# A change to a kernel

A Trainium2 kernel in Tile. Each change is traced through the code before it is run; then its result is given, and at the end why.

## The inputs

From the reference program:

~~~python
D_MODEL = 1024
BATCH = 1
SEQ = 256
DEPTH = 1
GRID_W = 64
CTX_LEN = 256
ATTN_WIDTH = 512
N_HEADS = 8
N_KV_HEADS = 2
HEAD_DIM = ATTN_WIDTH // N_HEADS
KV_REP = N_HEADS // N_KV_HEADS
KV_WIDTH = N_KV_HEADS * HEAD_DIM
CONV_WIDTH = D_MODEL - ATTN_WIDTH
CONV_HEADS = 8
CONV_K = 3
MIX_WIDTH = ATTN_WIDTH + CONV_WIDTH
IN_COLS = ATTN_WIDTH + 2 * KV_WIDTH + 3 * CONV_WIDTH
ROPE_THETA = 10000.0
ROPE_AXIS_DIM = HEAD_DIM // 2
ROPE_FREQS = ROPE_AXIS_DIM // 2
Q_BLOCK = 128
N_GROUPS = 4
EXPERTS_PER_GROUP = 8
N_EXPERTS = N_GROUPS * EXPERTS_PER_GROUP
TOP_K = 2
D_EXPERT = 768
MOE_BLOCK = 128
N_MOD = 6
EPS = 1e-6
N_META = 16
CHUNK = 128
PAD = CHUNK - N_META
RET_HEADS = 4
RET_DK = D_MODEL // RET_HEADS
RET_DV = 2 * RET_DK
SB_HEADS = D_MODEL // 64
SB_DH = 64
D_FF = -(-8 * D_MODEL // (3 * 256)) * 256
ROPE_BASE = 10000.0
NORM_EPS = 1e-6
GN_EPS = 1e-5
PROJ_WIDTH = sum(PROJ_SPLIT)
_drawn_inputs = setup_inputs
def setup_inputs(seed=0):
    out = dict(first_inputs(seed))
    for name, value in second_inputs(seed + 1).items():
        if name != "x":
            out[name + "_2"] = value
    return out
def setup_inputs(seed=0):
    import zlib
    import numpy as np
    out = dict(_drawn_inputs(seed))
    spreads = {}
    factors = {'norm1_g': 3.33,
     'q_norm_g': 8.0,
     'k_norm_g': 6.264,
     'attn_out_g': 4.248,
     'conv_out_g': 7.474,
     'norm2_g': 3.214,
     'norm_mix_post_2': 3.342,
     'norm_ffn_pre_2': 3.456,
     'norm_ffn_post_2': 4.617}
    for name, (base, spread) in spreads.items():
        noise = np.random.default_rng([zlib.crc32(name.encode()), seed]).standard_normal(out[name].shape)
        drawn = base * np.exp(spread * noise) if base else spread * noise
        out[name] = __import__('jax').numpy.asarray(drawn.astype(out[name].dtype))
    for name, factor in factors.items():
        out[name] = (out[name] * factor).astype(out[name].dtype)
    return out
~~~

## The kernel

This version passes the check below. Parts that the changes do not touch are left out, as marked.

~~~python
import math
from contextlib import ExitStack
import numpy as np
import concourse.bass as bass
import concourse.tile as tile
from concourse import mybir
from concourse._compat import with_exitstack
F32 = mybir.dt.float32
F32R = mybir.dt.float32r
BF = mybir.dt.bfloat16
AF = mybir.ActivationFunctionType
ALU = mybir.AluOpType
AX = mybir.AxisListType
PSUM = bass.MemoryType.PSUM
D = 1024
NE = 32
DE = 768
CAP = 32
EPS = 1e-6
GN_EPS = 1e-5
PIECE = 1536
FK = 2
FD = 0
YB = 1
HLB = 3
KP = 2
@with_exitstack
def block_pair_kernel(ctx: ExitStack, tc: tile.TileContext, A, out, dbg=None, stop=None):
    nc = tc.nc
    V, S, T, SP = nc.vector, nc.scalar, nc.tensor, nc.sync
    dbg = dbg or {}
    def dump(name, ap):
        if name in dbg:
            SP.dma_start(dbg[name], ap)
    const = ctx.enter_context(tc.tile_pool(name="const", bufs=1))
    mid_stack = ctx.enter_context(ExitStack())
    raw = ctx.enter_context(tc.tile_pool(name="raw", bufs=3))
    hlp = [None]
    cnt = [0]
    def nm(s):
        cnt[0] += 1
        return f"{s}_{cnt[0]}"
    def load_raw(src, n):
        t = raw.tile([128, 6144], F32, tag="raw", name=nm("raw"))
        SP.dma_start(t[:, :n], src)
        return t[:, :n]
    def split_w(ap, shape):
        n = int(np.prod(shape))
        h = hlp[0].tile([128, PIECE], F32R, tag="wh", name=nm("wh"))
        l = hlp[0].tile([128, PIECE], F32R, tag="wl", name=nm("wl"))
        pat = {1: "p (a) -> p a", 2: "p (a b) -> p a b"}[len(shape)]
        kw = {"a": shape[0]} if len(shape) == 2 else {}
        hv = h[:, :n].rearrange(pat, **kw) if len(shape) == 2 else h[:, :n]
        lv = l[:, :n].rearrange(pat, **kw) if len(shape) == 2 else l[:, :n]
        S.activation(hv, ap, AF.Copy)
        V.tensor_sub(lv, ap, hv)
        return hv, lv
    def const_load(name, shape, src=None, eng=None, pool=None):
        t = (pool or const).tile(shape, F32, tag=name, name=name, bufs=1)
        (eng or SP).dma_start(t, src if src is not None else A[name])
        return t
    def bcast_row(ap, n):
        return bass.AP(tensor=ap.tensor, offset=ap.offset, ap=[[0, 128], [1, n]])
    def rms_scale(pool, ss, m, n, P=128, eps=EPS):
        bf = 1 if m > 64 else 2
        v = pool.tile([P, m], F32, tag=f"rms_v{m}", name=nm("rv"), bufs=bf)
        r = pool.tile([P, m], F32, tag=f"rms_r{m}", name=nm("rr"), bufs=bf)
        t = pool.tile([P, m], F32, tag=f"rms_t{m}", name=nm("rt"), bufs=bf)
# ... lines 69 to 80 left out
    x_sb = const.tile([128, 2, D], F32, tag="x_sb", name="x_sb")
    mod_order = [0, 1, 2, 3]
    mid = mid_stack.enter_context(tc.tile_pool(name="mid", bufs=1, side="right"))
    AS = mid.tile([128, 2, D], F32, tag="AS", name="AS")
    ss2 = mid.tile([128, 2], F32, tag="ss2", name="ss2")
    A2b, sh2b = AS[:, 0], AS[:, 1]
    with ExitStack() as p1:
        big = p1.enter_context(tc.tile_pool(name="big", bufs=1, side="right"))
        sm = p1.enter_context(tc.tile_pool(name="sm", bufs=2, side="right"))
        hlp[0] = p1.enter_context(tc.tile_pool(name="hl1", bufs=2, side="right"))
        pacc = p1.enter_context(tc.tile_pool(name="pacc", bufs=2, space=PSUM))
        ptr = p1.enter_context(tc.tile_pool(name="ptr", bufs=2, space=PSUM))
        pms = p1.enter_context(tc.tile_pool(name="pms", bufs=2, space=PSUM))
        sc = sm.tile([128, 8, 2], F32, tag="sc", name="sc")
# ... lines 95 to 98 left out
        cst = const.tile([128, 8, 4], F32R, tag="cst", name="cst")
        S.activation(cst[:, :, 0:2], sc, AF.Copy)
        V.tensor_sub(cst[:, :, 2:4], sc, cst[:, :, 0:2])
        def mod_chunk(ci):
            rt = load_raw(A["w_mod"][ci], 4096)
            ps = pacc.tile([128, 512], F32, tag="pacc", name=nm("pm"))
# ... lines 105 to 110 left out
            m5 = sm.tile([5, 512], F32, tag="m5", name=nm("m5"), bufs=1)
# ... lines 112 to 114 left out
        def mod_bcast(ci, dst):
            m5 = mod_chunk(ci)
            pb = pms.tile([128, 512], F32, tag="pms", name=nm("pb"))
            T.matmul(pb, sel5[:, 2:130], m5, start=True, stop=True)
            return pb
        xnT = {}
        def norm_T(src, name, keep=None):
            dst = big.tile([128, 8, 256], F32, tag="T8", name="T" + name, bufs=2)
            for t in range(2):
                if keep is not None:
                    xt = keep[:, t, :]
                else:
                    xt = sm.tile([128, D], F32, tag="tokc", name=nm("tokc"), bufs=1)
                SP.dma_start(xt, src[t * 128:(t + 1) * 128, :])
                xn = sm.tile([128, D], F32, tag="xn", name=nm("xn"), bufs=1)
                ss = sm.tile([128, 1], F32, tag="ss", name=nm("ss"))
# ... lines 131 to 134 left out
                for g in range(2):
                    pt = ptr.tile([128, 4, 128], F32, tag="ptr", name=nm("pt"))
# ... lines 137 to 142 left out
        pcol = pms.tile([128, 16, 2], F32, tag="pcol", name="pcol", bufs=1)
# ... lines 144 to 148 left out
        cols = sm.tile([128, 16, 2], F32, tag="cols", name="cols", bufs=1)
# ... lines 150 to 153 left out
        for i, name in enumerate(("x", "c")):
            h = big.tile([128, 8, 256], F32R, tag="H" + name, name="H" + name)
            l = big.tile([128, 8, 256], F32R, tag="L" + name, name="L" + name)
# ... lines 157 to 166 left out
        qk_ps = [pacc.tile([128, 512], F32, tag="pacc", name=nm("pq")) for _ in range(2)]
        kv_ps = [pms.tile([128, 256], F32, tag="pms", name=nm("pkv")) for _ in range(2)]
        kvc_ps = [ptr.tile([128, 256], F32, tag="ptr", name=nm("pkc")) for _ in range(2)]
# ... lines 170 to 186 left out
        qs = big.tile([128, 2, 512], F32, tag="qs", name="qs")
        ks = big.tile([128, 4, 128], F32, tag="ks", name="ks")
        vs = big.tile([128, 4, 128], F32, tag="vs", name="vs")
        ssq = sm.tile([128, 24], F32, tag="ssq", name="ssq")
# ... lines 191 to 196 left out
        sqt = sm.tile([128, 1024], F32, tag="xn", name="sqt", bufs=1)
        S.activation(sqt, qs.rearrange("p t c -> p (t c)"), AF.Square)
        V.tensor_reduce(ssq[:, 0:16], sqt.rearrange("p (h d) -> p h d", d=64), axis=AX.X, op=ALU.add)
        sqk = sm.tile([128, 512], F32, tag="ropt", name="sqk", bufs=1)
# ... lines 201 to 209 left out
        def rope(xt, t, n):
            tmp = sm.tile([128, 512], F32, tag="ropt", name=nm("ropt"), bufs=1)
# ... lines 212 to 222 left out
        kT = big.tile([128, 512], F32, tag="kT", name="kT")
        qT = big.tile([128, 4, 256], F32, tag="qT", name="qT")
        for t in range(2):
            rope(ks[:, 2 + t], t, 128)
        pt = ptr.tile([128, 4, 128], F32, tag="ptr", name=nm("pt"))
# ... lines 228 to 230 left out
        for t in range(2):
            rope(qs[:, t], t, 512)
            pt = ptr.tile([128, 4, 128], F32, tag="ptr", name=nm("pt"))
# ... lines 234 to 241 left out
        cv = big.tile([128, 4, 256], F32, tag="cv", name="cv")
        pr_c = pms.tile([8, 256], F32, tag="pcol", name="pr_c", bufs=1)
        vpad = sm.tile([128, 258], F32, tag="vpad", name="vpad", bufs=1)
        V.memset(vpad, 0.0)
        for i in range(2):
            rt = load_raw(A["w_in"][1 + i], 6144)
            rv = rt.rearrange("p (k n) -> p k n", k=8)
            for cb in range(2):
                pcs = []
                for w3 in range(3):
                    c0 = w3 * 256 + cb * 128
                    wh, wl = split_w(rv[:, :, c0:c0 + 128], (8, 128))
                    ps = pacc.tile([128, 256], F32, tag="pacc", name=nm("pc"))
# ... lines 255 to 258 left out
                    if w3 < 2:
                        sb = sm.tile([128, 256], F32, tag=f"cv{w3}", name=nm("cvs"), bufs=1)
# ... lines 261 to 267 left out
                y = sm.tile([128, 256], F32, tag="cvq", name=nm("cvy"), bufs=1)
# ... lines 269 to 272 left out
                sq = sm.tile([128, 256], F32, tag="cvq", name=nm("cvq"), bufs=1)
                S.activation(sq, cv[:, ch], AF.Square)
                T.matmul(pr_c, selh[:, ch], sq, start=(ch == 0), stop=(ch == 3))
        mH = big.tile([128, 8, 256], F32R, tag="Hc", name="mH")
        mL = big.tile([128, 8, 256], F32R, tag="Lc", name="mL")
        def head_norm(src, pr, g, b0):
            r = rms_scale(sm, pr, 256, 1, P=8)
            for b in range(4):
                pb = pms.tile([128, 256], F32, tag="pms", name=nm("pb"))
                T.matmul(pb, selhT[:, b], r, start=True, stop=True)
                V.scalar_tensor_tensor(src[:, b], src[:, b], g[:, b:b + 1], pb, op0=ALU.mult, op1=ALU.mult)
            S.activation(mH[:, b0:b0 + 4], src, AF.Copy)
            V.tensor_sub(mL[:, b0:b0 + 4], src, mH[:, b0:b0 + 4])
        head_norm(cv, pr_c, cog, 4)
        aT = big.tile([128, 4, 256], F32, tag="qs", name="aT")
        for g in range(2):
            gp = slice(g * 64, (g + 1) * 64)
            for t in range(2):
                PT = big.tile([128, 4, 4, 128], F32, tag="T8", name=nm("PT"), bufs=2)
                for i in range(4):
                    ps = pacc.tile([128, 512], F32, tag="pacc", name=nm("psc"))
                    T.matmul(ps, qT[gp, i, t * 128:(t + 1) * 128], kT[gp, :], start=True, stop=True)
                    mx = sm.tile([128, 1], F32, tag="mx", name=nm("mx"))
                    V.tensor_reduce(mx, ps, axis=AX.X, op=ALU.max)
                    V.tensor_scalar(mx, mx, -0.125, None, op0=ALU.mult)
                    Pm = sm.tile([128, 512], F32, tag="Pm", name=nm("Pm"))
                    sm_ = sm.tile([128, 1], F32, tag="smx", name=nm("smx"))
# ... lines 300 to 302 left out
                    pt = ptr.tile([128, 4, 128], F32, tag="ptr", name=nm("pt"))
# ... lines 304 to 309 left out
                po = pacc.tile([64, 4, 128], F32, tag="pacc", name=nm("po"))
# ... lines 311 to 314 left out
        pr_a = pms.tile([8, 256], F32, tag="pcol", name="pr_a", bufs=1)
        for b in range(4):
            sq = sm.tile([128, 256], F32, tag="cvq", name=nm("cvq"), bufs=1)
# ... lines 318 to 322 left out
        gt1b = big.tile([128, D], F32, tag="Lx", name="gt1b")
        n2g = sm.tile([128, D], F32, tag="tokc", name="n2g", bufs=1)
# ... lines 325 to 334 left out
        pss = [pacc.tile([128, 512], F32, tag="pacc", name=nm("pw")) for _ in range(2)] + \
              [ptr.tile([128, 512], F32, tag="ptr", name=nm("pw")) for _ in range(2)]
        for half, kb in ((0, 4), (1, 0)):
            rt = load_raw(A["w_out"][1 - half], 4096)
            for k in range(4):
                wh, wl = split_w(rt[:, k * 1024:(k + 1) * 1024], (1024,))
                first, last = (half == 0 and k == 0), (half == 1 and k == 3)
                for t in range(2):
                    tk = slice(t * 128, (t + 1) * 128)
# ... lines 344 to 347 left out
        for t in range(2):
            for n in range(2):
                cs = slice(n * 512, (n + 1) * 512)
                tm = sm.tile([128, 512], F32, tag="ropt", name=nm("tm"), bufs=1)
                V.tensor_mul(tm, pss[2 * t + n], gt1b[:, cs])
                V.tensor_add(x_sb[:, t, cs], x_sb[:, t, cs], tm)
            sq = sm.tile([128, D], F32, tag="xn", name=nm("sq"), bufs=1)
# ... lines 355 to 357 left out
    mo = moe_stack.enter_context(tc.tile_pool(name="mo", bufs=1))
    ps = moe_stack.enter_context(tc.tile_pool(name="ps", bufs=4, space=PSUM))
    def ps2(shape, dt=F32):
        n = int(np.prod(shape[1:]))
        t = ps.tile([128, 1024 * (1 if dt == F32 else 2)], dt, tag="ps", name=nm("ps"))
        v = t[:shape[0], :n]
        if len(shape) == 3:
            v = v.rearrange("p (a b) -> p a b", a=shape[1])
        return v
    xb = [mo.tile([128, 2, D], BF, tag=f"xb{i}", name=f"xb{i}") for i in range(3)]
    Pm = mo.tile([128, 2, NE, 2, CAP], BF, tag="Pm", name="P1h")
    wslot = mo.tile([128, NE // 2], F32, tag="wslot", name="wslot")
    W = mo.tile([128, 2, NE], F32, tag="W", name="W")
    W_over = mo.tile([128, 2, NE], F32, tag="W_over", name="W_over")
    cmax = mo.tile([128, 1], mybir.dt.int32, tag="cmax", name="cmax")
    idb = const.tile([128, 128], BF, tag="idb", name="idb")
    V.tensor_copy(idb, ident)
    with ExitStack() as rs:
        ro = rs.enter_context(tc.tile_pool(name="ro", bufs=1, side="right"))
# ... lines 377 to 380 left out
        tri = ro.tile([128, 128], BF, tag="tri", name="tri")
        trif = const_load("tri_lt", [128, 128], pool=ro)
        V.tensor_copy(tri, trif)
        oneb = ro.tile([128, 128], BF, tag="oneb", name="oneb")
        V.memset(oneb, 1.0)
        onef = ro.tile([128, 1], F32, tag="onef", name="onef")
        V.memset(onef, 1.0)
        hx2 = ro.tile([128, 2, D], F32, tag="hx2", name="hx2")
        res = ro.tile([128, 2, D], F32, tag="res", name="res")
        hx2T = ro.tile([128, 8, 256], F32, tag="hx2T", name="hx2T")
# ... lines 391 to 403 left out
        lgT = ro.tile([36, 256], F32, tag="lgT", name="lgT")
# ... lines 405 to 408 left out
        lg = ro.tile([128, 2, 36], F32, tag="lg", name="lg")
# ... lines 410 to 415 left out
        def small(shape, name, dt=F32):
            return ro.tile([128] + shape, dt, tag=name, name=name)
        def bc(ap, n):
            return ap[:, :, None].to_broadcast([128, 2, n])
        def first_max(vals, n, name, mx):
            V.tensor_reduce(mx, vals, axis=AX.X, op=ALU.max)
            eq = small([2, n], name + "q")
            V.tensor_tensor(eq, vals, bc(mx, n), op=ALU.is_ge)
            V.tensor_tensor(eq, eq, rev[:, None, 8 - n:].to_broadcast([128, 2, n]), op=ALU.mult)
            m2 = small([2], name + "m")
            V.tensor_reduce(m2, eq, axis=AX.X, op=ALU.max)
            oh = small([2, n], name + "o")
            V.tensor_tensor(oh, eq, bc(m2, n), op=ALU.is_equal)
            return oh
# ... lines 430 to 462 left out
        SEL = small([2, NE], "SEL")
# ... lines 464 to 467 left out
        rp = ps2([128, 3, NE])
        T.matmul(rp[:, 0], tri, SELb[:, 0], start=True, stop=True)
        T.matmul(rp[:, 1], oneb, SELb[:, 0], start=True, stop=False)
        T.matmul(rp[:, 1], tri, SELb[:, 1], start=False, stop=True)
        T.matmul(rp[:, 2], oneb, SELb[:, 0], start=True, stop=False)
        T.matmul(rp[:, 2], oneb, SELb[:, 1], start=False, stop=True)
        rank = small([2, NE], "rank")
        V.tensor_copy(rank, rp[:, 0:2])
        cm = small([1], "cm")
        V.tensor_reduce(cm, rp[:, 2], axis=AX.X, op=ALU.max)
        V.tensor_copy(cmax, cm)
        V.scalar_tensor_tensor(W_over, rank, float(CAP), W, op0=ALU.is_ge, op1=ALU.mult)
        rk2 = small([2, NE], "rk2")
        V.scalar_tensor_tensor(rk2, SEL, -4096.0, rank, op0=ALU.mult, op1=ALU.add)
        PW = res.rearrange("p t (e s) -> p t e s", e=NE)
        wp = ps2([128, NE // 2])
        for t in range(2):
            for d in range(2):
                V.tensor_tensor(Pm[:, t, :, d], iom[:, None, :].to_broadcast([128, NE, CAP]),
                                rk2[:, t, :, None].to_broadcast([128, NE, CAP]), op=ALU.is_equal)
            V.tensor_tensor(PW[:, t], Pm[:, t, :, 0], W[:, t, :, None].to_broadcast([128, NE, CAP]), op=ALU.mult)
        for e in range(NE):
            for d in range(2):
                for t in range(2):
                    T.matmul(wp[(e % 2) * 64 + d * 32:(e % 2) * 64 + d * 32 + 32, e // 2:e // 2 + 1],
                             PW[:, t, e], onef, start=(t == 0), stop=(t == 1),
                             tile_position=(0, (e % 2) * 64 + d * 32))
        V.tensor_copy(wslot, wp)
    mid_stack.close()
    dump("W", W)
    mw = moe_stack.enter_context(tc.tile_pool(name="mw", bufs=1, reuse_waits="tile"))
    hlp[0] = moe_stack.enter_context(tc.tile_pool(name="hl2", bufs=HLB, reuse_waits="tile"))
    acc = mw.tile([128, 2, D], F32, tag="acc", name="acc")
    gt2b = mw.tile([128, D], F32, tag="gt2b", name="gt2b")
    NK = 8 - FK
    X4s = [mw.tile([128, max(FK, 1), 2, 64], F32, tag=f"X4{i}", name=f"X4{i}") for i in range(2)]
    for i in range(2):
        V.memset(X4s[i], 0.0)
    def gather(p):
        px = ps2([128, 8, 64])
        for j in range(8):
            for t in range(2):
                for b in range(3):
                    xv = xb[b][:, t].rearrange("p (q j) -> p j q", j=8)
                    T.matmul(px[:, j], xv[:, j], Pm[:, t, 2 * p:2 * p + 2, 0, :],
                             start=(t == 0 and b == 0), stop=(t == 1 and b == 2))
        X = mw.tile([128, NK, 2, 64], F32R, tag="X", name=nm("X"), bufs=2)
        X4 = X4s[p % 2]
        pe = px.rearrange("p j (e s) -> p j e s", e=2)
        S.activation(X[:, :, :, 0:32], pe[:, 0:NK], AF.Copy)
        V.tensor_sub(X[:, :, :, 32:64], pe[:, 0:NK], X[:, :, :, 0:32])
        if FK:
            S.activation(X4[:, :, :, 0:32], pe[:, NK:8], AF.Copy)
        pst = ps2([128, 256], BF)
        for t in range(2):
            T.transpose(pst[:, t * 128:(t + 1) * 128],
                        Pm[:, t, 2 * p:2 * p + 2].rearrange("p e d s -> p (e d s)"), idb)
        ST = mw.tile([128, 256], F32R, tag="ST", name=nm("ST"), bufs=3)
        S.activation(ST, pst, AF.Copy)
        return X, X4, ST
    def expert_in(rt, XX, half, GU, which):
        X, X4, _ = XX
        po = ps2([64, 2, 512])
        rv = rt.rearrange("p (k n) -> p k n", k=8)
        for k in range(FK):
            for n in range(2):
                T.matmul(po[:, n, 0:384], X4[:, k, half, :], rv[:, NK + k, n * 384:(n + 1) * 384],
                         start=(k == 0), stop=False)
        for q in range(NK // KP):
            wh, wl = split_w(rv[:, KP * q:KP * q + KP], (KP, 768))
            for k in range(KP):
                kk = KP * q + k
                for w in (wh, wl):
                    for n in range(2):
                        T.matmul(po[:, n, 0:384], X[:, kk, half, :], w[:, k, n * 384:(n + 1) * 384],
                                 start=(kk == 0 and not FK and w is wh), stop=(kk == NK - 1 and w is wl))
        S.activation(GU[half * 64:half * 64 + 64, which].rearrange("p (n f) -> p n f", n=2), po[:, :, 0:384], AF.Copy)
    last_silu = [None]
    def expert_mid(GU):
        sums = []
        for which in range(2):
            gv = GU[:, which].rearrange("p (f b) -> p b f", b=6)
            pt = ps2([128, 6, 128])
            for b in range(6):
                T.transpose(pt[:, b], gv[:, b], ident)
            sv = mw.tile([128, 12, 32], F32, tag=f"sv{which}", name=nm("sv"), bufs=1 + which)
            V.tensor_reduce(sv, pt.rearrange("p b (e h s) -> p (b e) s h", e=2, h=2), axis=AX.X, op=ALU.add)
            sums.append(sv)
        sg, su = sums
        last_silu[0] = S.activation(sg, sg, AF.Silu)
        V.tensor_mul(su, sg, su)
        st = mw.tile([128, 12, 64], F32R, tag="st", name=nm("st"), bufs=2)
        S.activation(st[:, :, 0:32], su, AF.Copy)
        V.tensor_sub(st[:, :, 32:64], su, st[:, :, 0:32])
        return st, su
    def expert_out(rt, sts, half, yq):
        st, su = sts
        po = ps2([64, 2, 512])
        rv = rt.rearrange("p (b n) -> p b n", b=6)
        NB = 6 - FD
        for n in range(2):
            for g in range(0, NB, 3):
                gn = min(3, NB - g)
                wh, wl = split_w(rv[:, g:g + gn, n * 512:(n + 1) * 512], (gn, 512))
                for b in range(gn):
                    bb = g + b
                    for w in (wh, wl):
                        T.matmul(po[:, n], st[:, 2 * bb + half, :], w[:, b],
                                 start=(bb == 0 and w is wh), stop=(bb == NB - 1 and w is wl))
            for b in range(NB, 6):
                T.matmul(po[0:32, n], su[:, 2 * b + half, :], rv[:, b, n * 512:(n + 1) * 512],
                         start=False, stop=(b == 5), skip_group_check=True)
        S.activation(yq[half * 64:half * 64 + 64].rearrange("p (n f) -> p n f", n=2), po, AF.Copy)
    def scale_out(yq, p):
        yH = mw.tile([128, D], F32R, tag="yH", name=nm("yH"), bufs=YB)
        yL = mw.tile([128, D], F32R, tag="yL", name=nm("yL"), bufs=YB)
        S.activation(yH, yq, AF.Copy, scale=wslot[:, p:p + 1])
        V.scalar_tensor_tensor(yL, yq, wslot[:, p:p + 1], yH.bitcast(F32), op0=ALU.mult, op1=ALU.subtract)
        return yH, yL
    def scatter(ys, first):
        for t in range(2):
            po = ps2([128, 2, 512])
            for i, (ST, yH, yL) in enumerate(ys):
                for w in (yH, yL):
                    for n in range(2):
                        T.matmul(po[:, n], ST[:, t * 128:(t + 1) * 128], w[:, n * 512:(n + 1) * 512],
                                 start=(i == 0 and w is yH), stop=(i == len(ys) - 1 and w is yL))
            pf = po.rearrange("p n f -> p (n f)")
            if first:
                V.tensor_copy(acc[:, t], pf)
            else:
                V.tensor_add(acc[:, t], acc[:, t], pf)
    wg = A["w_gate"].rearrange("e (p j) f -> e p (j f)", j=8)
    wu = A["w_up"].rearrange("e (p j) f -> e p (j f)", j=8)
    wd = A["w_down"].rearrange("e (p b) n -> e p (b n)", b=6)
    NP = NE // 2
    chunks = []
    for p in range(NP + 1):
        for i in range(2):
            if p < NP:
                chunks += [wg[2 * p + i], wu[2 * p + i]]
            if p:
                chunks.append(wd[2 * p - 2 + i])
    ahead = []
    def next_load():
        return ahead.pop(0) if ahead else load_raw(chunks.pop(0), 6144)
    def over_capacity():
        xT = [mw.tile([128, 4, 256], F32, tag=tag, name="ov" + tag, bufs=YB) for tag in ("yH", "yL")]
        for t in range(2):
            x = mw.tile([128, D], F32, tag="yq", name=nm("ovr"))
            V.tensor_add(x, xb[0][:, t], xb[1][:, t])
            V.tensor_add(x, x, xb[2][:, t])
            xv = x.rearrange("p (q j) -> p j q", j=8)
            pt = ps2([128, 8, 128])
            for j in range(8):
                T.transpose(pt[:, j], xv[:, j], ident)
            for g in range(2):
                V.tensor_copy(xT[g][:, :, t * 128:(t + 1) * 128], pt[:, 4 * g:4 * g + 4])
        with tc.For_i(0, NE, 1) as e:
            wc = mw.tile([128, 2], F32, tag="wc", name="wc")
            V.tensor_copy(wc[:, :, None], W_over[:, :, bass.ds(e, 1)])
            hT = mw.tile([128, 6, 256], F32, tag="GU", name="ovh", bufs=2)
            for b in range(6):
                pg = []
                for w, tag in (("w_gate", "wh"), ("w_up", "wl")):
                    wt = hlp[0].tile([128, PIECE], F32, tag=tag, name=nm("ov" + tag))
                    wv = wt[:, :1024].rearrange("p (j f) -> p j f", j=8)
                    SP.dma_start(wv, A[w][bass.ds(e, 1), :, b * 128:(b + 1) * 128]
                                 .rearrange("o (p j) f -> p (o j) f", j=8))
                    po = ps2([128, 256])
                    for k in range(8):
                        T.matmul(po, wv[:, k], xT[k // 4][:, k % 4], start=(k == 0), stop=(k == 7))
                    pg.append(po)
                S.activation(hT[:, b], pg[0], AF.Silu)
                V.tensor_mul(hT[:, b], hT[:, b], pg[1])
            py = [ps2([128, 2, 512]) for _ in range(2)]
            for b in range(6):
                wt = hlp[0].tile([128, PIECE], F32, tag="wh" if b % 2 else "wl", name=nm("ovd"))
                SP.dma_start(wt[:, :D], A["w_down"][bass.ds(e, 1), b * 128:(b + 1) * 128, :]
                             .rearrange("o p n -> p (o n)"))
                for t in range(2):
                    for n in range(2):
                        T.matmul(py[t][:, n], hT[:, b, t * 128:(t + 1) * 128], wt[:, n * 512:(n + 1) * 512],
                                 start=(b == 0), stop=(b == 5))
            for t in range(2):
                V.scalar_tensor_tensor(acc[:, t], py[t].rearrange("p n f -> p (n f)"), wc[:, t:t + 1], acc[:, t],
                                       op0=ALU.mult, op1=ALU.add)
    nxt = gather(0)
    prev = None
    ys = []
    for p in range(NP + 1):
        XX = nxt
        if p < NP:
            GU = mw.tile([128, 2, DE], F32, tag="GU", name=nm("GU"), bufs=2)
        if prev:
            yq = mw.tile([128, D], F32, tag="yq", name=nm("yq"))
        for half in range(2):
            if p < NP:
                for which in range(2):
                    expert_in(next_load(), XX, half, GU, which)
            if half == 0 and p + 1 < NP:
                nxt = gather(p + 1)
            if prev:
                expert_out(next_load(), prev[0], half, yq)
        if prev:
            ys.append((prev[1],) + scale_out(yq, p - 1))
            if len(ys) == YB:
                scatter(ys, p == YB)
                ys = []
        if p < NP:
            prev = (expert_mid(GU), XX[2])
        if p == NP // 2:
            for _ in range(3):
                ahead.append(load_raw(chunks.pop(0), 6144))
            top = nc.values_load(cmax[0:1, 0:1], min_val=0, max_val=256)
            with tc.If(top > CAP):
                over_capacity()
    dump("moe", acc)
    for ci in range(2):
        cs = slice(ci * 512, (ci + 1) * 512)
        rt = load_raw(A["w_mod"][10 + ci], 4096)
        pm = ps2([4, 512])
        for q in range(4):
            h, l = split_w(rt[:, q * 1024:(q + 1) * 1024].rearrange("p (k n) -> p k n", k=2), (2, 512))
            for k in range(2):
                kk = 2 * q + k
                T.matmul(pm, cst[:, kk, :], h[:, k], start=(kk == 0), stop=False)
                T.matmul(pm, cst[:, kk, :], l[:, k], start=False, stop=(kk == 7))
        m5 = mw.tile([5, 512], F32, tag="m5", name=nm("m5"))
        SP.dma_start(m5[4:5, :], A["b_mod"][10 + ci:11 + ci, :])
        V.tensor_copy(m5[:4], pm)
        pb = ps2([128, 512])
        T.matmul(pb, sel5[:, 2:130], m5, start=True, stop=True)
        S.activation(gt2b[:, cs], pb, AF.Copy)
    for t in range(2):
        V.tensor_mul(acc[:, t], acc[:, t], gt2b)
        V.tensor_add(x_sb[:, t], x_sb[:, t], acc[:, t])
    moe_stack.close()
    with tc.issue_after(last_silu[0].ins):
        S.preload_act_table_set("natural_log_exp_and_others")
    s2 = ctx.enter_context(tc.tile_pool(name="s2", bufs=1, reuse_waits="tile"))
    hlp[0] = ctx.enter_context(tc.tile_pool(name="hl3", bufs=2, reuse_waits="tile"))
    pp_pool = ctx.enter_context(tc.tile_pool(name="pp", bufs=8, space=PSUM, reuse_waits="tile"))
    def pp(shape):
        t = pp_pool.tile([128, 512], F32, tag="pp", name=nm("pp"))
        n = int(np.prod(shape[1:]))
        v = t[:shape[0], :n]
        return v.rearrange("p (a b) -> p a b", a=shape[1]) if len(shape) == 3 else v
    rowg = s2.tile([128, D], F32, tag="rowg", name="rowg_f")
    SP.dma_start(rowg, bcast_row(A["final_g"], D))
    gmix = const_load("norm_mix_pre_2", [128, 8], pool=s2)
    gffn = const_load("norm_ffn_pre_2", [128, 8], pool=s2)
    hT = s2.tile([128, 8, 272], F32R, tag="hH", name="h2H")
    hTl = s2.tile([128, 8, 272], F32R, tag="hL", name="h2L")
    mst = s2.tile([128, 8, 4, 16], F32R, tag="mst", name="mst")
    def sumsq(src, P, junk_name):
        junk = s2.tile([128, D], F32, tag="junk", name=nm(junk_name))
        ss = s2.tile([128, 1], F32, tag="ss1", name=nm("ss1"), bufs=2)
        S.activation(junk[:P], src, AF.Square, accum_out=ss[:P])
        return junk, ss
    def norm_to_T(src, P, gains, c0):
        xn, ss = sumsq(src, P, "xn2")
        r = rms_scale(s2, ss[:P], 1, D, P=P)
        V.tensor_scalar(xn[:P], src, r, None, op0=ALU.mult)
        for g in range(2):
            pt = pp([128, 4, P])
            for j in range(4):
                jj = 4 * g + j
                T.transpose(pt[:, j], xn[:P, jj * 128:(jj + 1) * 128], ident[:P, :P])
            for j in range(4):
                jj = 4 * g + j
                gc = gains[:, jj:jj + 1]
                S.activation(hT[:, jj, c0:c0 + P], pt[:, j], AF.Copy, scale=gc)
                V.scalar_tensor_tensor(hTl[:, jj, c0:c0 + P], pt[:, j], gc, hT[:, jj, c0:c0 + P].bitcast(F32),
                                       op0=ALU.mult, op1=ALU.subtract)
    meta = s2.tile([16, D], F32, tag="meta", name="meta")
    SP.dma_start(meta, A["meta_tokens_2"])
    norm_to_T(meta, 16, gmix, 0)
    for i in range(2):
        V.tensor_copy(mst[:, :, i], hT[:, :, 0:16])
        V.tensor_copy(mst[:, :, 2 + i], hTl[:, :, 0:16])
    for t in range(2):
        _, ss = sumsq(x_sb[:, t], 128, "sq1")
        r = rms_scale(s2, ss, 1, D)
        V.scalar_tensor_tensor(x_sb[:, t], x_sb[:, t], r, rowg, op0=ALU.mult, op1=ALU.mult)
        norm_to_T(x_sb[:, t], 128, gmix, 16 + 128 * t)
    dump("fb", x_sb)
    def proj_T(rv, c0, x0, n, K=8, act=None, po=None, st=True, sp=True):
        aH, aL = act if act else (hT, hTl)
        wh, wl = split_w(rv[:, :, c0:c0 + 128], (K, 128))
        po = pp([128, n]) if po is None else po
        for k in range(K):
            T.matmul(po, wh[:, k], aH[:, k, x0:x0 + n], start=(st and k == 0), stop=False)
            T.matmul(po, wh[:, k], aL[:, k, x0:x0 + n], start=False, stop=False)
            T.matmul(po, wl[:, k], aH[:, k, x0:x0 + n], start=False, stop=(sp and k == K - 1))
        return po
    def proj_tok(rv, c0, n, with_meta):
        po = [pp([128, n]) for _ in range(2)]
        pm = pp([64, n]) if with_meta else None
        kp = 1024 // n
        for q in range(8 // kp):
            wh, wl = split_w(rv[:, q * kp:(q + 1) * kp, c0:c0 + n], (kp, n))
            for k in range(kp):
                kk = q * kp + k
                f, l = kk == 0, kk == 7
                for t in range(2):
                    tk = slice(16 + t * 128, 144 + t * 128)
                    T.matmul(po[t], hT[:, kk, tk], wh[:, k], start=f, stop=False)
                    T.matmul(po[t], hT[:, kk, tk], wl[:, k], start=False, stop=False)
                    T.matmul(po[t], hTl[:, kk, tk], wh[:, k], start=False, stop=l)
                if with_meta:
                    ml = mst[:, kk].rearrange("p a b -> p (a b)")
                    T.matmul(pm, ml, wh[:, k], start=f, stop=False)
                    T.matmul(pm, ml, wl[:, k], start=False, stop=l)
        return po, pm
    yret = s2.tile([128, 8, 256], F32, tag="yret", name="yret")
    ysb = s2.tile([128, 8, 256], F32, tag="ysb", name="ysb")
    with ExitStack() as rs:
        rp_ = rs.enter_context(tc.tile_pool(name="rp", bufs=1, reuse_waits="tile"))
        cosr = const_load("cosr", [128, 272], pool=rp_)
        sinr = const_load("sinr", [128, 272], pool=rp_)
        dx = const_load("dx", [128, 4, 384], pool=rp_)
        dm = const_load("dm", [16, 4, 256], pool=rp_)
        def rot(pa, pb, c0, n, name):
            o = rp_.tile([128, 2, 272], F32, tag=name, name=nm(name))
            t1 = rp_.tile([128, 272], F32, tag="rt1", name=nm("rt1"))
            t2 = rp_.tile([128, 272], F32, tag="rt2", name=nm("rt2"))
            c, s_ = cosr[:, c0:c0 + n], sinr[:, c0:c0 + n]
            V.tensor_mul(t1[:, :n], pa, c)
            V.tensor_mul(t2[:, :n], pb, s_)
            V.tensor_sub(o[:, 0, :n], t1[:, :n], t2[:, :n])
            t1 = rp_.tile([128, 272], F32, tag="rt1", name=nm("rt1"))
            t2 = rp_.tile([128, 272], F32, tag="rt2", name=nm("rt2"))
            V.tensor_mul(t1[:, :n], pa, s_)
            V.tensor_mul(t2[:, :n], pb, c)
            V.tensor_add(o[:, 1, :n], t1[:, :n], t2[:, :n])
            return o
        for h in range(4):
            rv = load_raw(A["w_ret"][h, 0], 6144).rearrange("p (k n) -> p k n", k=8)
            rw = load_raw(A["w_ret"][h, 1], 6144).rearrange("p (k n) -> p k n", k=8)
            q = rot(proj_T(rv, 0, 16, 256), proj_T(rv, 128, 16, 256), 16, 256, "rq")
            k = rot(proj_T(rv, 256, 0, 272), proj_T(rv, 384, 0, 272), 0, 272, "rk")
            vt = rp_.tile([128, 2, 512], F32, tag="vt", name=nm("vt"))
            vm = rp_.tile([32, 512], F32, tag="vm", name=nm("vm"))
            for hf, (src, c0) in enumerate(((rv, 512), (rw, 0))):
                cs = slice(hf * 256, (hf + 1) * 256)
                po, pm = proj_tok(src, c0, 256, True)
                for t in range(2):
                    S.activation(vt[:, t, cs], po[t], AF.Copy)
                V.tensor_copy(vm[:, cs], pm[32:64])
                V.tensor_add(vm[:, cs], vm[:, cs], pm[0:32])
            po, _ = proj_tok(rw, 256, 512, False)
            sg = rp_.tile([128, 2, 512], F32, tag="sg", name=nm("sg"))
            for t in range(2):
                S.activation(sg[:, t], po[t], AF.Exp, scale=-1.0)
                V.tensor_scalar(sg[:, t], sg[:, t], 1.0, None, op0=ALU.add)
                V.reciprocal(sg[:, t], sg[:, t])
                V.tensor_mul(sg[:, t], sg[:, t], po[t])
            sc = rp_.tile([128, 384], F32, tag="sc", name=nm("sc"))
            scm = rp_.tile([16, 256], F32, tag="scm", name=nm("scm"))
            px, pm = pp([128, 384]), pp([16, 256])
            for d in range(2):
                T.matmul(px[:, 0:256], k[:, d, 16:144], q[:, d, 0:256], start=(d == 0), stop=(d == 1))
            for d in range(2):
                T.matmul(px[:, 256:384], k[:, d, 144:272], q[:, d, 128:256], start=(d == 0), stop=(d == 1))
            for d in range(2):
                T.matmul(pm, k[:, d, 0:16], q[:, d, 0:256], start=(d == 0), stop=(d == 1))
            V.tensor_mul(sc, px, dx[:, h])
            V.tensor_mul(scm, pm, dm[:, h])
            yH = rp_.tile([128, 4, 256], F32R, tag="yrH", name=nm("yrH"))
            yL = rp_.tile([128, 4, 256], F32R, tag="yrL", name=nm("yrL"))
            for t in range(2):
                py = pp([128, 512])
                T.matmul(py, scm[:, t * 128:(t + 1) * 128], vm[0:16], start=True, stop=False)
                T.matmul(py, sc[:, t * 128:(t + 1) * 128], vt[:, 0], start=False, stop=(t == 0))
                if t == 1:
                    T.matmul(py, sc[:, 256:384], vt[:, 1], start=False, stop=True)
                bs = rp_.tile([128, 6], F32, tag="bs", name=nm("bs"), bufs=2)
                mv = rp_.tile([128, 2], F32, tag="mv", name=nm("mv"), bufs=2)
                V.bn_stats(bs, py)
                V.bn_aggr(mv, bs)
                r = rms_scale(s2, mv[:, 1:2], 1, 1, eps=GN_EPS)
                y = rp_.tile([128, 512], F32, tag="y", name=nm("y"), bufs=2)
                V.tensor_scalar(y, py, mv[:, 0:1], r, op0=ALU.subtract, op1=ALU.mult)
                V.tensor_mul(y, y, sg[:, t])
                pt = pp([128, 4, 128])
                for b in range(4):
                    T.transpose(pt[:, b], y[:, b * 128:(b + 1) * 128], ident)
                S.activation(yH[:, :, t * 128:(t + 1) * 128], pt, AF.Copy)
                V.tensor_sub(yL[:, :, t * 128:(t + 1) * 128], pt, yH[:, :, t * 128:(t + 1) * 128])
            ro_ = load_raw(A["w_ret_out_2"][h], 4096).rearrange("p (k n) -> p k n", k=4)
            for cb in range(8):
                po = proj_T(ro_, cb * 128, 0, 256, K=4, act=(yH, yL))
                if h == 0:
                    S.activation(yret[:, cb], po, AF.Copy)
                else:
                    V.tensor_add(yret[:, cb], yret[:, cb], po)
    dump("yret", yret)
    with ExitStack() as rs:
        bp = rs.enter_context(tc.tile_pool(name="bp", bufs=1, reuse_waits="tile"))
        lt = const_load("low_tri", [128, 128], pool=bp)
        ut = const_load("tri_lt2", [128, 128], src=A["tri_lt"], pool=bp)
        ltm = const_load("low_tri_m", [128, 128], pool=bp)
        onh = const_load("ones_h", [128, 4, 128], pool=bp)
        one = bp.tile([128, 128], F32, tag="one", name="one")
        V.memset(one, 1.0)
        mask2 = ut[:, None, :].to_broadcast([128, 2, 128])
        def ends(ap):
            return ap.rearrange("p (a b) -> p a b", b=128)[:, 0::2]
        def log_sig(z, n, name, bufs):
            e = bp.tile([128, n], F32, tag=name + "e", name=nm("e"), bufs=bufs)
            sp_ = bp.tile([128, n], F32, tag=name + "s", name=nm("s"), bufs=bufs)
            S.activation(e, z, AF.Abs)
            S.activation(e, e, AF.Exp, scale=-1.0)
            S.activation(e, e, AF.Ln, bias=1.0)
            V.scalar_tensor_tensor(sp_, z, 0.0, e, op0=ALU.max, op1=ALU.add)
            V.tensor_sub(e, z, sp_)
            return sp_, e
        for g in range(4):
            rv = load_raw(A["w_sb"][g], 6144).rearrange("p (k n) -> p k n", k=8)
            q = bp.tile([128, 2, 256], F32, tag="sq", name=nm("sq"))
            k = bp.tile([128, 2, 272], F32, tag="sk", name=nm("sk"))
# ... lines 890 to 893 left out
            vt = bp.tile([128, 2, 256], F32, tag="svt", name=nm("svt"))
            vs_ = bp.tile([32, 256], F32, tag="svs", name=nm("svs"))
            vm = bp.tile([128, 64], F32, tag="svm", name=nm("svm"))
# ... lines 897 to 938 left out
            yH = bp.tile([128, 2, 256], F32R, tag="ysH", name=nm("ysH"))
            yL = bp.tile([128, 2, 256], F32R, tag="ysL", name=nm("ysL"))
# ... lines 941 to 966 left out
    def add_normed(po, rg, t):
        ss = s2.tile([128, 2], F32, tag="ss2b", name=nm("ss2b"), bufs=2)
        junk = s2.tile([128, D], F32, tag="junk", name=nm("jk"))
        for n in range(2):
            S.activation(junk[:, n * 512:(n + 1) * 512], po[n], AF.Square, accum_out=ss[:, n:n + 1])
        V.tensor_add(ss[:, 0:1], ss[:, 0:1], ss[:, 1:2])
        r = rms_scale(s2, ss[:, 0:1], 1, D)
        tm = s2.tile([128, D], F32, tag="junk", name=nm("tm"))
        for n in range(2):
            cs = slice(n * 512, (n + 1) * 512)
            V.scalar_tensor_tensor(tm[:, cs], po[n], r, rg[:, cs], op0=ALU.mult, op1=ALU.mult)
        V.tensor_add(x_sb[:, t], x_sb[:, t], tm)
    with ExitStack() as rs:
        gp = rs.enter_context(tc.tile_pool(name="gp", bufs=1, reuse_waits="tile"))
        mH = gp.tile([128, 8, 256], F32R, tag="mH", name="m2H")
        mL = gp.tile([128, 8, 256], F32R, tag="mL", name="m2L")
        rowm = gp.tile([128, D], F32, tag="rowm", name="rowm")
        SP.dma_start(rowm, bcast_row(A["norm_mix_post_2"], D))
        for c4 in range(4):
            rv = load_raw(A["w_gates"][c4], 4096).rearrange("p (k n) -> p k n", k=8)
            for c in range(2):
                cb = 2 * c4 + c
                ms = []
                for i, y in enumerate((yret, ysb)):
                    po = proj_T(rv, i * 256 + c * 128, 16, 256)
                    sg = gp.tile([128, 256], F32, tag=f"sg{i}", name=nm("sg"), bufs=2)
# ... lines 993 to 1005 left out
    NF = 22
    with ExitStack() as rs:
        fp = rs.enter_context(tc.tile_pool(name="fp", bufs=1, reuse_waits="tile"))
        fH = fp.tile([128, NF, 256], F32R, tag="fH", name="fH")
        fL = fp.tile([128, NF, 256], F32R, tag="fL", name="fL")
        rowm = fp.tile([128, D], F32, tag="rowm", name="rowf")
        SP.dma_start(rowm, bcast_row(A["norm_ffn_post_2"], D))
        off = 0
        for c in range(8):
# ... lines 1015 to 1018 left out
            for i in range(nb):
                fb = 3 * c + i
                pa = proj_T(rv, i * 128, 16, 256)
                sg = fp.tile([128, 256], F32, tag="fsg", name=nm("fsg"), bufs=2)
# ... lines 1023 to 1038 left out
def pack(inputs):
    g = {k: np.asarray(v) for k, v in inputs.items()}
    f = np.float32
    P = {}
# ... lines 1043 to 1093 left out
    P["w_ffn_out_2"] = g["w_ffn_out_2"].reshape(22, 128, D).transpose(1, 0, 2).reshape(128, 22 * D)
    half = 128
    inv = (f(10000.0) ** (-np.arange(half, dtype=f) / f(half))).astype(f)
    ang = inv[:, None] * np.arange(272, dtype=f)[None, :]
    P["cosr"], P["sinr"] = np.cos(ang), np.sin(ang)
# ... lines 1099 to 1114 left out
    P["rev8"] = np.tile(np.arange(8, 0, -1, dtype=f), (128, 1))
    P["iota_m"] = np.tile(np.arange(CAP, dtype=f) - f(4096), (128, 1))
# ... lines 1117 to 1124 left out
    colsi = np.tile(np.arange(64, dtype=f), 4)
# ... lines 1126 to 1139 left out
_OUT = ((1, 256, 1024), "float32")
def kernel(**inputs):
# ... lines 1142 to 1145 left out
    for name, a in pack(inputs).items():
        arrays[f"in_{name}"] = a
        aps[name] = nc.dram_tensor(f"in_{name}", a.shape, mybir.dt.from_np(a.dtype), kind="ExternalInput").ap()
    out = nc.dram_tensor("out", (256, 1024), F32, kind="ExternalOutput").ap()
# ... lines 1150 to 1154 left out
~~~

## The check

Each version is built for the chip and then run in the instruction-level simulator with its race detector on. The run must end, and the outputs must be finite and agree with the reference within bounds. A version can fail by a data race, a semaphore race, a deadlock, NaN or inf, wrong values, a read of memory that it has not written, or a refusal by the build. The simulator fills memory that was never written with NaN and refuses most reads of bytes that still belong to an earlier tile. Tile gives a tile its slot at its first write; tiles of one tag take their slots in the order in which the code first writes them, while other ready work may be reordered; a deadlock over slots is found when the kernel is built.

## Change 1, to the kernel above

~~~diff
--- before.py
+++ after.py
@@ -665,23 +665,26 @@
             if p < NP:
                 for which in range(2):
                     expert_in(next_load(), XX, half, GU, which)
-            if half == 0 and p + 1 < NP:
-                nxt = gather(p + 1)
+            if half == 0:
+                if ys:
+                    scatter(ys, p == 2)
+                    ys = []
+                if p + 1 < NP:
+                    nxt = gather(p + 1)
+            elif p < NP:
+                cur = (expert_mid(GU), XX[2])
             if prev:
                 expert_out(next_load(), prev[0], half, yq)
         if prev:
             ys.append((prev[1],) + scale_out(yq, p - 1))
-            if len(ys) == YB:
-                scatter(ys, p == YB)
-                ys = []
-        if p < NP:
-            prev = (expert_mid(GU), XX[2])
+        prev = cur
         if p == NP // 2:
             for _ in range(3):
                 ahead.append(load_raw(chunks.pop(0), 6144))
             top = nc.values_load(cmax[0:1, 0:1], min_val=0, max_val=256)
             with tc.If(top > CAP):
                 over_capacity()
+    scatter(ys, False)
     dump("moe", acc)
     for ci in range(2):
         cs = slice(ci * 512, (ci + 1) * 512)
~~~

### Trace

1. The diff, hunk by hunk.
- The half-0 branch of the pair loop now runs `scatter(ys, p == 2)` before `gather(p + 1)`. It touches `ys` (tags ST, yH, yL), a `ps` PSUM tile and `acc`.
- An `elif p < NP` branch at half 1 makes `cur = (expert_mid(GU), XX[2])` before the second `expert_out`. It touches tags GU, ps, sv0, sv1 and st.
- The scatter after `scale_out` is removed, so `ys` lives into the next trip.
- `prev = cur` replaces the guarded assignment.
- A final `scatter(ys, False)` stands after the loop. No shape, pool, tag or buffer count changes.

2. Python names and the trips.
- Trip p=0: `prev` is None and `ys` is empty. Half 0 runs `gather(1)`. Half 1 sets `cur` from GU(0), then `prev = cur`, so `cur` is bound before its first read.
- Trip p=1: half 0 sees an empty `ys` and gathers 2. Half 1 makes mid(1). Both `expert_out` calls use `prev[0]` = mid(0), because `prev` is not replaced until the trip ends. `ys` receives ST(0), yH(0), yL(0).
- Trip p=2: half 0 scatters pair 0 with first=True, so `V.tensor_copy(acc[:, t], pf)` fills both halves of `acc` before any add.
- Trip p=16: half 0 scatters pair 14. The `elif` is skipped, `expert_out` serves pair 15, and `ys` gets pair 15. The final scatter adds it before `dump` and before `V.tensor_mul(acc[:, t], acc[:, t], gt2b)`. Sixteen pairs are scattered once each.

3. Does the weight order still match `chunks`? The list per p and i is gate, up, then down of the previous pair. The calls of `next_load()` per half remain gate, up, down, and neither scatter, gather nor `expert_mid` takes a load. The order matches.

4. Does the earlier `expert_mid` run out of st or sv slots? At trip p it writes st(p) while st(p-1) is still to be read by `expert_out` at half 1. Tag st has `bufs=2`, and st(p-2) had its last read in trip p-1. Tag sv0 has one slot, and sg(p-1) was last read in the previous `expert_mid`. Tag sv1 has two. With `FD = 0` the loop `for b in range(NB, 6)` is empty, so `su` has no reader after mid. GU(p) is complete at that point, since both halves of `expert_in` precede it. These slots suffice.

5. Does ST with three slots suffice? At trip p, half 0, scatter reads ST(p-2) and then gather writes ST(p+1). Those still live are ST(p-1) and ST(p), plus the new one: three. The fourth tile back is ST(p-2), whose last reads come before the new first write in the code. For p=2, ST(3) takes the slot of ST(0), already scattered. This closes, but only because scatter stands before gather.

6. yH and yL in ordinary trips: `bufs=YB` with `YB = 1` gives one slot each. `scale_out` at the end of trip p writes yH(p-1), and the preceding tile yH(p-2) was read by the scatter in half 0 of the same trip. Each write comes after the old tile's last reader, so plain trips close.

7. PSUM tag `ps`: four slots of 1024 fp32, two banks each. Every tile is written and evacuated within its own helper. `scatter` evacuates `po` for each t by a VectorE op. Calling it between `expert_in` and `gather` leaves no `ps` tile open across helpers.

8. The middle trip p=8 needs more care. At its half 0, `scatter` consumes pair 6. At its end, `ys.append((prev[1],) + scale_out(yq, p - 1))` creates yH(7) and yL(7). Formerly `scatter` followed at once. Now `ys` stays full while the code reaches `if p == NP // 2:`, which is 16 // 2 = 8. It preloads three `raw` tiles, then traces `with tc.If(top > CAP): over_capacity()`.

9. What does `over_capacity` allocate? Its first line is `xT = [mw.tile([128, 4, 256], F32, tag=tag, name="ov" + tag, bufs=YB) for tag in ("yH", "yL")]`. These are the same pool `mw`, the same tags and the same single slot. The first write is `V.tensor_copy(xT[g][:, :, t * 128:(t + 1) * 128], pt[:, 4 * g:4 * g + 4])` at t=0.
That write needs the release of yH(7) (and for g=1 of yL(7)). A tile's release depends on all its accessors, and the matmuls of `scatter(ys, p == 2)` in trip p=9 are accessors.

10. Could those scatter matmuls be scheduled ahead of the If, so the slot is freed in time? They write `po = ps2([128, 2, 512])`, a tile of tag `ps`. Inside the If, `over_capacity` has earlier tiles of that tag: `pt = ps2([128, 8, 128])`, then the `ps2([128, 256])` tiles and the two `py` tiles. First writes within one tag follow code order, so the trip-9 `po` cannot be first written before those.
The `expert_in` tiles of trip 9 also come between. The If is scheduled as one discrete unit, so a scatter matmul cannot be slipped into its middle after `pt` is written.

11. The cycle is therefore: the If unit needs the slot of yH(7); that slot needs the trip-9 scatter matmuls; those need their `po` first write; that must follow the `ps` first writes in the If unit. It does not depend on the value of `top`, because the block is traced and allocated whether or not it would be taken at run time.

12. The other tags in `over_capacity`. Tag yq: yq(7) was last read by `scale_out`, before the If. Tag GU, two slots: GU(7) and GU(8) were finished by their `expert_mid` calls. Tags wh and wl: no weight piece is pending, since `expert_out` is complete. `raw` is not used inside. `acc` is a single live tile, and adding overflow before pair 7 only changes the order of the sum. Of the tags whose slots `over_capacity` claims, only yH and yL are held across the block.

13. Weighing. Arithmetic, load order, initialization of `acc` and slot counts all hold in the plain trips. The one fault is the pending pair 7 at p=8: its one-slot tiles have a reader after the If, while the If claims the same slots. It is certain on every schedule and should appear while the kernel is being built, before any value is computed. The forecast is a slot deadlock.

Verdict before the run: it deadlocks (chance of passing: 4 in 100).

### Result

The version deadlocked.

~~~text
DeadlockException: Deadlock detected!
Tile m5_1499_8296 (needed by I-8297, InstDMACopy from kernel.py::700) is waiting for a slot of tag 'm5' of pool 'mw' (bufs=1); all of that tag's slots are held by m5_1487_8255.
Tile ovyH_5397 (needed by I-5396, BassTileConditionalBlock from kernel.py::685) is waiting for a slot of tag 'yH' of pool 'mw' (bufs=1); all of that tag's slots are held by yH_947_5372.
Tile raw_1019_5824 (needed by I-5825, InstDMACopy from kernel.py::45) is waiting for a slot of tag 'raw' of pool 'raw' (bufs=3); all of that tag's slots are held by raw_949_5376, raw_950_5378, raw_951_5380.
If the tiles on a line above must be live at the same time, raise bufs= for their tag or give some of them another tag.
  line 1153, in kernel: with tile.TileContext(nc) as tc:
~~~

## Trying a fix

Steps 8 to 11 already found this fault. `ovyH_5397` is needed by the conditional block `I-5396`, and the slot of tag `yH` is held by `yH_947_5372`, pair 7. Lines `m5` and `raw` queue behind that block. The repair must scatter pair 7 before the block.

~~~diff
--- before.py
+++ after.py
@@ -680,4 +680,6 @@
         prev = cur
         if p == NP // 2:
+            scatter(ys, False)
+            ys = []
             for _ in range(3):
                 ahead.append(load_raw(chunks.pop(0), 6144))
~~~

At p=8 pair 7 is scattered before the block, so the last readers of its `yH` and `yL` precede the first writes of `ovyH` and `ovyL`. Trip 9 finds `ys` empty and skips its scatter; sixteen pairs are still added once each, and `acc` was filled at p=2. The remaining risk is a fault that the deadlock hid around the earlier `expert_mid`, but the counts of `st`, `ST`, `GU` and `ps` close. Chance of passing: 93 in 100.

The patched version passed the check.

The run confirms that scattering pair 7 before the block removes the deadlock, and that no second fault lay behind it for the check; the patched version was not run on a chip. The patch cures the slot cycle. It gives up the deferral for pair 7 alone, whose scatter no longer runs in trip 9. By the code, the same two lines could also stand just after the `ahead` loop, before `with tc.If(top > CAP):`; that was not run. The word "must" in the try is too strict: the message also names a larger `bufs=` or another tag, and neither was tried here.

## Why change 1 failed

Two rules decide. By the slot order stated with the check, tiles of one tag are first written in code order. Tile also schedules a conditional block as one unit. The trace applied both to the printed tags. Before the change, `if len(ys) == YB:` with `YB = 1` scattered each pair directly after `scale_out`, so no `yH` or `yL` tile was pending when `over_capacity` was traced.

On a chip. The build stops while the instructions are being ordered, so no program exists and nothing reaches a chip.

The trace in hindsight. The forecast was right. Steps 8 to 11 decided it. The message confirms `yH`, while `yL` and the wait through tag `ps` are not named in it and rest on the code and the slot order. Step 5 counts loosely in "The fourth tile back is ST(p-2)": counted back from ST(p+1) it is the third, which is what `bufs=3` reuses, so three slots do suffice. Its "only because scatter stands before gather" goes too far: in the other order the first write of ST(p+1) would wait for the scatter, whose `po` could take another of the four `ps` slots, so no cycle follows from the printed code. The patched version's pass supports steps 2 to 7 on name binding, load order and the plain-trip slots. The trace did not foresee the `raw` and `m5` waits. It named no second fault, and no verdict step rested on left-out lines.

To carry over. When a consumer is deferred to the next trip of an unrolled loop, check every block traced between producer and consumer for a claim on the same tags. If the pending tiles hold every slot that the block needs, and the consumer must first write a tile of another tag whose earlier tiles are first written in that block, the two wait on each other.
